# A change to a kernel

A Trainium2 kernel in raw Bass. Each change is traced through the code before it is run; then its result is given, and at the end why.

## The inputs

From the reference program:

~~~python
D_MODEL = 1024
BATCH = 1
SEQ = 1024
DEPTH = 1
D_RNN = 512
N_RNN_BLOCKS = 8
RNN_BLOCK = D_RNN // N_RNN_BLOCKS
CONV_WIDTH = 4
LRU_C = 8.0
N_HEADS = 8
HEAD_DIM = 64
D_ATTN = N_HEADS * HEAD_DIM
N_IDX_HEADS = 8
IDX_DIM = 64
MAX_TOPK = 256
Q_BLOCK = 128
D_MIX = D_RNN + D_ATTN
SPLITS = (D_RNN, D_RNN, D_ATTN, HEAD_DIM, HEAD_DIM, D_ATTN, N_IDX_HEADS * IDX_DIM, IDX_DIM, N_IDX_HEADS)
D_IN = sum(SPLITS)
EPS = 1e-6
kernel_name = "hymba_rglru_dsa_adaln_block"
_drawn_inputs = setup_inputs
def setup_inputs(seed: int = 0) -> dict:
    key = jax.random.key(seed)
    ks = jax.random.split(key, 16)
    f32 = jnp.float32
    x = jax.random.normal(ks[0], (BATCH, SEQ, D_MODEL), f32)
    c = jax.random.normal(ks[1], (BATCH, D_MODEL), f32)
    norm_g = 1.0 + 0.02 * jax.random.normal(ks[2], (DEPTH, D_MODEL), f32)
    ada_w = jax.random.normal(ks[3], (DEPTH, D_MODEL, 3 * D_MODEL), f32) * (0.5 * D_MODEL ** -0.5)
    ada_b = 0.02 * jax.random.normal(ks[4], (DEPTH, 3 * D_MODEL), f32)
    w_in = jax.random.normal(ks[5], (DEPTH, D_MODEL, D_IN), f32) * (D_MODEL ** -0.5)
    conv_w = jax.random.normal(ks[6], (DEPTH, CONV_WIDTH, D_RNN), f32) * (CONV_WIDTH ** -0.5)
    conv_b = 0.02 * jax.random.normal(ks[7], (DEPTH, D_RNN), f32)
    lru_wx = jax.random.normal(ks[8], (DEPTH, N_RNN_BLOCKS, RNN_BLOCK, RNN_BLOCK), f32) * (RNN_BLOCK ** -0.5)
    lru_bx = 0.02 * jax.random.normal(ks[9], (DEPTH, D_RNN), f32)
    lru_wa = jax.random.normal(ks[10], (DEPTH, N_RNN_BLOCKS, RNN_BLOCK, RNN_BLOCK), f32) * (RNN_BLOCK ** -0.5)
    lru_ba = 0.02 * jax.random.normal(ks[11], (DEPTH, D_RNN), f32)
    a_c = jax.random.uniform(ks[12], (DEPTH, D_RNN), f32, 0.9, 0.999)
    a0 = a_c ** (1.0 / LRU_C)
    lru_a = jnp.log(a0) - jnp.log1p(-a0)
    w_out = jax.random.normal(ks[13], (DEPTH, D_MIX, D_MODEL), f32) * (D_MIX ** -0.5)
    final_g = 1.0 + 0.02 * jax.random.normal(ks[14], (D_MODEL,), f32)
    return {"x": x, "c": c, "norm_g": norm_g, "ada_w": ada_w, "ada_b": ada_b, "w_in": w_in,
            "conv_w": conv_w, "conv_b": conv_b, "lru_wx": lru_wx, "lru_bx": lru_bx,
            "lru_wa": lru_wa, "lru_ba": lru_ba, "lru_a": lru_a, "w_out": w_out, "final_g": final_g}
def setup_inputs(seed=0):
    import zlib
    import numpy as np
    out = dict(_drawn_inputs(seed))
    spreads = {}
    factors = {'norm_g': 8.0, 'conv_b': 3.405, 'lru_bx': 39.484, 'lru_ba': 41.867, 'final_g': 8.875}
    for name, (base, spread) in spreads.items():
        noise = np.random.default_rng([zlib.crc32(name.encode()), seed]).standard_normal(out[name].shape)
        drawn = base * np.exp(spread * noise) if base else spread * noise
        out[name] = __import__('jax').numpy.asarray(drawn.astype(out[name].dtype))
    for name, factor in factors.items():
        out[name] = (out[name] * factor).astype(out[name].dtype)
    return out
~~~

## The kernel

This version passes the check below. Parts that the changes do not touch are left out, as marked.

~~~python
from contextlib import ExitStack
import concourse.bass as bass
from concourse import mybir
F32 = mybir.dt.float32
F32R = mybir.dt.float32r
BF16 = mybir.dt.bfloat16
F16 = mybir.dt.float16
I32 = mybir.dt.int32
P = 128
S = 1024
D = 1024
KC = D // P
NT = S // P
HALF = 512
HD = 64
NH = 8
D_RNN = 512
CT = D_RNN // P
CONV = 4
LRU_C = 8.0
TOPK = 256
EPS = 1e-6
BIG = 3.0e38
MOD_GROUPS = [(0, 3), (3, KC)]
SEARCH_BITS = 31
COL = dict(xr=0, gr=512, q=1024, kv=1536, ga=1664, qi=2176, kiwi=2688)
D_IN = 2760
TILES = [("kiwi", 0, 72)] + [("qi", p, P) for p in range(4)]
for _ct in range(CT):
    TILES += [("xr", _ct, P), ("gr", _ct, P)]
TILES += [("gate", 0, P), ("kv", 0, P)] + [("q", p, P) for p in range(4)] + [("ga", p, P) for p in range(4)]
NJ = len(TILES)
J = {(kind, n): j for j, (kind, n, _) in enumerate(TILES)}
STEPS = {j: 1 if t[0] == "gate" else KC for j, t in enumerate(TILES)}
SLAB = {}
for _j, (_kind, _n, _w) in enumerate(TILES):
    if _kind != "gate":
        SLAB[_j] = len(SLAB)
SLAB_TILE = {w: j for j, w in SLAB.items()}
NW = len(SLAB)
PICK = [7, 6, 5, 4, 3, 2]
ACT_COLS = 3
PAIRS = ((7, 2), (6, 3), (5, 4))
UNITS = [(i, h) for h in range(NH) for a, b in PAIRS for i in (a, b)]
def keys_of(i):
    return (i + 1) * P
SCORE_OFF = {i: sum(keys_of(t) for t in range(2, i)) for i in range(2, NT)}
BIAS_OFF = {i: sum(keys_of(t) for t in range(i)) for i in range(NT)}
RAW_KINDS = ("kiwi", "qi", "ga", "kv", "q")
RAW_USE = [j for j, t in enumerate(TILES) if t[0] in RAW_KINDS]
EVAC = {j: n for n, j in enumerate(j for j, t in enumerate(TILES) if t[0] not in ("xr", "gr"))}
HALVES = [j for j in RAW_USE if TILES[j][0] != "ga"]
QS = [j for j in RAW_USE if TILES[j][0] in ("qi", "q")]
ATT = [1, 0, 4, 7, 6, 5, 3, 2]
LAG_T = 1
LAG_PV = LAG_T + 2
LAG_O = LAG_T + 3
LAG_Y = LAG_T + 10
LAG_OUT = LAG_T + 12
LAST_STEP = 64 + LAG_OUT
MASK_AT = {4 * c + 1: c for c in range(ACT_COLS)}
WO_START = 5
OUT_START = 20
PIECES = {g: [2 * (g - OUT_START), 2 * (g - OUT_START) + 1] for g in range(OUT_START, 2 * OUT_START - LAG_OUT)}
PIECES.update({g: [g - LAG_OUT] for g in range(2 * OUT_START - LAG_OUT, LAST_STEP)})
HEAD_UNITS = 2 * len(PICK)
FIRST_US = 46.0
SPLIT_US = 3.9
COUNT_A_US = (1.35, 1.25, 1.15)
COUNT_US = (1.0, 0.87, 0.74)
OWN_US = 0.55
UPDATE_US = 0.44
MASK_ORDER = (3, 4, 5, 0, 1, 2)
def stages():
    work = {}
    def add(engine, event, us, rank, *after):
        work[event] = (engine, us, rank, [a if isinstance(a[0], tuple) else (a, 0.1) for a in after])
    raw_use = [j for j, t in enumerate(TILES) if t[0] in RAW_KINDS]
    stacks = [j for j, t in enumerate(TILES) if t[0] in ("qi", "q")]
    for j, (kind, n, _) in enumerate(TILES):
        w = SLAB.get(j)
        for k in range(STEPS[j]):
            need = []
            if k == 0:
                need.append(("split", w) if w is not None else ("gacc", KC - 1))
                if j >= 2:
                    before = TILES[j - 2][:2]
                    need.append({"xr": ("conv", before[1], 3), "gr": ("grm", before[1])}.get(before[0], ("evac", j - 2)))
            if j or k:
                need.append((("kstep", j, k - 1) if k else ("kstep", j - 1, STEPS[j - 1] - 1), 0.0))
            add("PE", ("kstep", j, k), 1.8 if kind == "gate" else 1.37, 10, *need)
        done = (("kstep", j, STEPS[j] - 1), 0.2)
        rnn_free = [("yr", c) for c in range(CT) if J["gr", c] < j]
        if kind not in ("xr", "gr"):
            need = [done] + (rnn_free[-1:] if kind in RAW_KINDS else [])
# ... lines 96 to 124 left out
        if kind == "gr":
# ... lines 126 to 129 left out
            for g in (0, 1):
                before = ("sig", c, 0) if g else ("sig", c - 1, 1) if c else ("relu", len(UNITS) - 2)
                add("PE", ("gates", c, g), 1.9, 1, (("conv", c, 3), 0.3), before)
            add("ACT", ("sig", c, 0), 1.2, 2, ("gates", c, 0), ("stack", J["qi", 3]), *([("rnn", c - 1, 3)] if c else []))
            add("ACT", ("sig", c, 1), 1.2, 2, ("gates", c, 1), *([("rnn", c - 1, 3)] if c else []))
            add("POOL", ("pool_gx", c), 2.5, 2, ("sig", c, 0))
            add("ACT", ("decay", c), 3.7, 2, (("sig", c, 1), 0.0), *([("rnn", c - 1, 4)] if c else []))
            add("ACT", ("root", c), 2.4, 2, (("decay", c), 0.0))
            for step, (us, after) in enumerate(((1.3, [("root", c)]), (1.3, [("root", c)]), (0.8, []), (1.3, [("pool_gx", c)]), (2.3, []))):
                add("DVE", ("rnn", c, step), us, 3, *after, *([(("rnn", c, step - 1), 0.1)] if step else []))
            add("POOL", ("yr", c), 2.5, 2, ("rnn", c, 4), ("grm", c))
    for w in range(NW):
        need = [("split", w - 2)] if w >= 2 else []
        if w >= 3:
            need.append((("load", w - 1), 0.0))
        add("SP", ("load", w), 0.7, 2, *need)
        need = [(("load", w), 5.0)]
        if w >= 2:
            need.append(("kstep", SLAB_TILE[w - 2], KC - 1))
        add("POOL", ("split", w), SPLIT_US, 5, *need)
    add("PE", ("wi",), 0.9, 1, ("evac", 0), ("kstep", 1, KC - 1))
    add("ACT", ("wi_out",), 0.3, 1, ("wi",))
    for u, (i, h) in enumerate(UNITS):
        n = keys_of(i)
        need = [(("stack", J["qi", h // 2]), 2.8), (("stack", J["kiwi", 0]), 2.8), ("wi_out",)]
        if u >= 2:
            need.append(("relu", u - 2))
        if u:
            need.append((("idx", u - 1), 0.0))
        add("PE", ("idx", u), 2 * n / 2400 + 0.06, 2, *need)
        add("ACT", ("relu", u), 0.2 + n / 1200, 1, ("idx", u), *([("sum", u - 2)] if u >= 2 else []))
        add("DVE", ("sum", u), 0.2 + n / (950 if h else 1800), 1, ("relu", u), *([(("sum", u - 1), 0.0)] if u else []))
    last = len(UNITS) - 1
    for k in range(KC):
        add("SP", ("adag", k), 0.7, 3, (("kstep", 0, k), 0.5))
        add("DVE", ("gacc", k), 1.3, 4, (("adag", k), 5.0))
    add("SP", ("gateb",), 0.7, 3, ("yr", CT - 1))
    add("PE", ("vtr",), 0.9, 1, ("evac", J["kv", 0]), ("sig", CT - 1, 1))
    add("ACT", ("vcopy",), 1.2, 2, ("vtr",))
    add("POOL", ("vlo",), 1.3, 4, ("vcopy",))
    add("POOL", ("causal",), 3.4, 1, ("sum", last))
    add("POOL", ("bias01",), 1.2, 6, ("sum", last))
    for c in range(len(PICK)):
        add("DVE", ("nonneg", c), 0.3 + keys_of(PICK[c]) / 960, 2, (("causal",), -0.5 * (len(PICK) - 1 - c)), *([(("nonneg", c - 1), 0.0)] if c else []))
    add("DVE", ("prep",), 3.5, 2, ("nonneg", len(PICK) - 1))
    add("ACT", ("sign",), 3.0, 2, (("prep",), -2.5))
    for it in range(SEARCH_BITS):
        for c in range(ACT_COLS):
            add("ACT", ("count_a", it, c), COUNT_A_US[c], 6, ("sign",), *([("update", it - 1, c)] if it else []))
            add("DVE", ("update", it, c), UPDATE_US, 1, ("count_a", it, c), ("prep",))
        for c in range(3):
            need = (("count", it, c - 1) if c else ("own", it - 1)) if c or it else ("prep",)
            add("DVE", ("count", it, c), COUNT_US[c], 6, (need, 0.0))
        add("DVE", ("own", it), OWN_US, 5, (("count", it, 2), 0.1))
    add("DVE", ("post",), 5.0, 4, *[("update", SEARCH_BITS - 1, c) for c in range(ACT_COLS)])
    add("DVE", ("own_thr",), 0.3, 4, ("own", SEARCH_BITS - 1))
    before = []
    for c in MASK_ORDER:
        n = keys_of(PICK[c])
        add("ACT", ("cmp", c), 0.5 + n / 1200, 5, ("post",) if c < ACT_COLS else ("own_thr",), *[("cmp", b) for b in before])
        if c >= ACT_COLS:
            add("DVE", ("mask", c), 1.0 + n / 280, 7, ("cmp", c), *[("mask", b) for b in before])
        before = [c]
    free = dict(PE=FIRST_US, ACT=FIRST_US, DVE=FIRST_US, POOL=0.0, SP=0.0)
    end = {}
    order = {engine: [] for engine in free}
    slots = []
    todo = list(work)
    while todo:
        ready = []
        for event in todo:
            engine, us, rank, after = work[event]
            if all(a in end for a, _ in after):
                if event[0] in ("relu", "sig") and slots[0] != event:
                    continue
                ready.append((max([free[engine]] + [end[a] + lag for a, lag in after]), rank, len(ready), event))
        first = {}
        for r in sorted(ready):
            engine = work[r[3]][0]
            if engine not in first:
                first[engine] = r
            elif r[0] <= first[engine][0]:
                first[engine] = min(first[engine], r, key=lambda x: x[1])
        start, _, _, event = min(first.values())
        engine, us = work[event][:2]
        end[event] = free[engine] = start + us
        order[engine].append(event)
        todo.remove(event)
        if event[0] == "idx":
            slots.append(("relu", event[1]))
        if event[0] == "gates":
            slots.append(("sig",) + event[1:])
        if event[0] in ("relu", "sig"):
            slots.pop(0)
    return order
ORDER = stages()
SLOT, PAIR, BEFORE = {}, {}, {}
for _o in ORDER["PE"]:
    if _o[0] in ("idx", "gates"):
        _pair = 2 + _o[1] % 2 if _o[0] == "idx" else 2
        BEFORE[_o] = max([SLOT[b] for b in SLOT if PAIR[b] == _pair], default=None)
        SLOT[_o], PAIR[_o] = len(SLOT), _pair
IDX_SLOTS = max(SLOT["idx", u] for u in range(len(UNITS))) + 1
def pt_ring():
    uses = {}
    for g in range(LAST_STEP + 1):
        if g >= LAG_Y and (g - LAG_Y) % 8 == 0 and (g - LAG_Y) // 8 < NT:
            uses["Y", (g - LAG_Y) // 8, 0] = len(uses)
        if LAG_T <= g < 64 + LAG_T:
            i = ATT[(g - LAG_T) // 8]
            for b in range((keys_of(i) + HALF - 1) // HALF):
                uses["T", g - LAG_T, b] = len(uses)
    return uses
PT_USE = pt_ring()
def use_t(use):
    return sum(what == "T" and u < use for (what, n, b), u in PT_USE.items())
def last_t(g):
    return max(u for (what, n, b), u in PT_USE.items() if what == "T" and n == g)
PT_BY_USE = {u: key for key, u in PT_USE.items()}
def layer_kernel(nc, x, small, ada_w, ada_b, w_tiles, lru_wx, lru_wa, w_out, final_g, out):
    ALU = mybir.AluOpType
    ACT = mybir.ActivationFunctionType
    X = mybir.AxisListType.X
    with ExitStack() as ctx:
        def sem(name):
            return ctx.enter_context(nc.semaphore(name))
# ... lines 256 to 258 left out
        def region(size):
            at = free[0]
            free[0] += size
            assert free[0] <= end, (free[0], end)
            return at
        def sb(name, at, shape, dt=F32):
            t = nc.alloc_sbuf_tensor_at(name, shape, dt, offset=at)
            return t
        R_H = region(65536)
        ada = [sb(f"ada{k}", R_H + 8192 * k, [P, 2048]) for k in range(KC)]
        h_hi = sb("h_hi", R_H, [P, KC, S], F32R)
        h_lo = sb("h_lo", R_H + 32768, [P, KC, S], F32R)
        wo_hi = sb("wo_hi", R_H, [P, KC, D], F32R)
        wo_raw = sb("wo_raw", R_H + 32768, [P, KC, D])
        wo_lo = sb("wo_lo", R_H + 32768, [P, KC, D], F32R)
        R_W = region(24576)
        w_raw = [sb(f"w_raw{b}", R_W + 4096 * b, [P, KC, P]) for b in range(2)]
        w_hi = [sb(f"w_hi{b}", R_W + 8192 + 4096 * b, [P, KC, P], F32R) for b in range(2)]
        w_lo = [sb(f"w_lo{b}", R_W + 16384 + 4096 * b, [P, KC, P], F32R) for b in range(2)]
        prob = [sb(f"prob{b}", R_W + 4096 * b, [P, S]) for b in range(2)]
        prob_early = sb("prob_early", R_W + 2048, [P, keys_of(1)])
        pt_hi = sb("pt_hi", R_W + 8192, [P, NT, 2, P], F32R)
        pt_lo = sb("pt_lo", R_W + 16384, [P, NT, 2, P], F32R)
        R_Q = region(32768)
        x_sb = sb("x_sb", R_Q, [P, NT, D])
        qs = sb("qs", R_Q, [P, NH, S], F32R)
        R_K = region(8192)
        key_hi = sb("key_hi", R_K, [P, S], F32R)
        key_lo = sb("key_lo", R_K + 4096, [P, S], F32R)
        R_V = region(4096)
        lru_w = sb("lru_w", R_V, [P, 2, CT, P])
        v_pair = sb("v_pair", R_V, [P, NT, P], F32R)
        R_S = region(4 * sum(keys_of(i) for i in range(2, NT)))
        score_sb = sb("score_sb", R_S, [P, sum(keys_of(i) for i in range(2, NT))])
        tie, rank = {}, {}
        for i in range(2, NT):
            tie[i] = sb(f"tie{i}", R_S + 4 * SCORE_OFF[i], [P, keys_of(i)], BF16)
            rank[i] = sb(f"rank{i}", R_S + 4 * SCORE_OFF[i] + 2 * keys_of(i), [P, keys_of(i)], F16)
        R_B = region(2 * sum(keys_of(i) for i in range(NT)))
        bias_sb = sb("bias_sb", R_B, [P, sum(keys_of(i) for i in range(NT))], BF16)
        acc = sb("acc", R_B, [P, 2 * D])
        relu_sb = [sb(f"relu{b}", R_B + 4096 * b, [P, S]) for b in range(2)]
        junk = {i: bias_sb[:, BIAS_OFF[i]:BIAS_OFF[i] + keys_of(i)] for i in range(NT)}
        R_R = region(12288)
        raw = sb("raw", R_R, [P, S])
        half_hi = sb("half_hi", R_R + 4096, [P, S], F32R)
        half_lo = sb("half_lo", R_R + 8192, [P, S], F32R)
        gate_b = sb("gate_b", R_R + 4096, [P, D])
        v_raw = sb("v_raw", R_R + 8192, [P, NT, HD])
        x_res = [sb("x_res0", R_R, [P, D]), sb("x_res1", R_S, [P, D])]
        yr_hi = [sb(f"yr_hi{b}", R_S + 4096 + 2048 * b, [P, CT, P], F32R) for b in range(2)]
        pv_sb = [sb(f"pv{b}", R_R + 4096 + 1024 * b, [P, 2, P]) for b in range(2)]
        o_sb = sb("o_sb", R_R + 6144, [P, NH * HD])
        prob_late = sb("prob_late", R_S + 12288, [P, S])
        sq_junk = sb("sq_junk", R_S + 16384, [P, HALF], BF16)[:, :]
        at = (R_R + 8192, R_S + 8192)
        ya_hi = [sb(f"ya_hi{b}", at[b], [P, 4, P], F32R) for b in range(2)]
        ya_raw = [sb(f"ya_raw{b}", at[b] + 2048, [P, 4, P]) for b in range(2)]
        ya_lo = [sb(f"ya_lo{b}", at[b] + 2048, [P, 4, P], F32R) for b in range(2)]
        R_YR = region(16384)
        R_GA = region(16384)
        xt = sb("xt", R_YR, [P, KC, S])
        ada_g = sb("ada_g", R_YR, [P, KC, D])
        yr = sb("yr", R_YR, [P, CT, S])
        yr_lo = sb("yr_lo", R_YR, [P, CT, S], F32R)
        ga = sb("ga", R_GA, [P, 4, S])
        R_G = region(4096)
        rnn = {}
        for n, name in enumerate(("gr", "xc", "th")):
            rnn[name] = sb("rnn_" + name, R_GA + 4096 * n, [P, S])
        tg = sb("tg", R_GA + 12288, [P, S])[:, :]
        for n, name in enumerate(("gx", "a", "s")):
            rnn[name] = sb("rnn_" + name, R_R + 4096 * n, [P, S])
        gate_bc = sb("gate_bc", R_G, [P, D])
        gate_acc = sb("gate_acc", R_G, [P, D])
        q_free = sb("q_free", R_Q, [P, NH, S])
        fg_bc = q_free[:, :, 0:P]
        yg = [q_free[:, 4 * n:4 * n + 4, P:2 * P] for n in range(2)]
        ident = sb("ident", region(512), [P, P])
        fold = sb("fold", region(256), [P, HD])
        sm = sb("sm", region(256), [P, 64])
        tinies = sb("tinies", region(896), [P, 224])
        used = [0]
        def tiny(n, dt=F32):
            used[0] += n
            assert used[0] <= 224
            t = tinies[:, used[0] - n:used[0]]
            return t if dt == F32 else t.bitcast(dt)
        c_act = tiny(KC)
        ss = tiny(NT)
# ... lines 349 to 356 left out
        w_idx = tiny(NT * NH)
        nK = tiny(6)
        cnt = tiny(6)
        thr = tiny(6)
        cand = tiny(6)
        neg_thr = tiny(6)
        sign = tiny(6)
        pick = tiny(6)
        miss = tiny(ACT_COLS, I32)
        negmax = tiny(3)
        rsum = tiny(NH * 2)
        rinv = tiny(2)
        ssq = tiny(4)
        pairs = [ctx.enter_context(nc.psum_tensor(f"pair{b}", [P, 2 * HALF], F32)) for b in range(4)]
        psum = [pairs[b // 2][:, (b % 2) * HALF:(b % 2 + 1) * HALF] for b in range(8)]
        proj_ps = ((0, 1), (2, 3))
        own_miss = psum[7][:, 0:len(PICK) - ACT_COLS].bitcast(I32)
        low, carry = (psum[7][:, ACT_COLS * n:ACT_COLS * (n + 1)].bitcast(I32) for n in (2, 3))
        small_in = sem("small_in")
        x_in = [sem(f"x_in{t}") for t in range(NT)]
# ... lines 377 to 385 left out
        dve_c = sem("dve_c")
# ... lines 387 to 431 left out
        counted = sem("counted")
# ... lines 433 to 435 left out
        cand_d = sem("cand_d")
# ... lines 437 to 472 left out
        def bank(b, w=HALF):
            return psum[b][:, 0:w]
        def prob_of(g):
            return (prob[0], prob[1], prob_late if g >= 16 else prob_early)[g % 3]
        def f32(ap):
            return ap.bitcast(F32)
        block = ctx.enter_context(nc.Block())
        @block.sync
        def _(sp):
            def load_slab(w):
                kind, n, width = TILES[SLAB_TILE[w]]
                c0 = COL[kind] + n * P
                if w >= 2:
                    sp.wait_ge(w_split, w - 1)
                src = w_tiles[:, KC * c0:KC * (c0 + width)].rearrange("p (k c) -> p k c", k=KC)
                sp.dma_start(w_raw[w % 2][:, :, 0:width], src).then_inc(w_in_s[w % 2], 16)
            sp.dma_start(sm[:, :], small).then_inc(small_in, 16)
            for t in range(NT):
# ... lines 491 to 500 left out
            for o in ORDER["SP"]:
                if o[0] == "load" and o[1] >= 2:
                    load_slab(o[1])
                if o[0] == "stack":
# ... lines 505 to 510 left out
                    else:
                        even, odd = 2 * n, 2 * n + 1
                        for dst, src in ((qs[0:64, even, :], half_hi[0:64, :]), (qs[64:128, even, :], half_lo[0:64, :]),
                                         (qs[64:128, odd, :], half_hi[64:128, :]), (qs[0:64, odd, :], half_lo[64:128, :])):
                            sp.dma_start(f32(dst), f32(src)).then_inc(stacked, 16)
                if o[0] == "adag":
                    k = o[1]
                    sp.wait_ge(h_lo_ok, k + 1)
                    sp.dma_start(ada_g[:, k, :], ada_w[k * P:(k + 1) * P, 2 * D:3 * D]).then_inc(adag_in[k], 16)
                if o[0] == "gateb":
                    sp.wait_ge(rnn_done, CT)
                    sp.dma_start(gate_b[:, :], ada_b[2 * D:3 * D].rearrange("(a d) -> a d", a=1)
                                 .partition_broadcast(P)).then_inc(gateb_in, 16)
            sp.wait_ge(proj_done, NJ)
            for m in range(KC):
                sp.dma_start(wo_raw[:, m, :], w_out[m * P:(m + 1) * P, :]).then_inc(wo_in[m], 16)
            sp.wait_ge(bias_ok, len(PICK))
            sp.wait_ge(ga_ok, 4)
            for ti in range(2):
# ... lines 530 to 547 left out
        def _(pool):
            chained = [0]
            def link(ins):
                chained[0] += 1
                ins.then_inc(pool_c, 1)
                pool.wait_ge(pool_c, chained[0])
# ... lines 554 to 564 left out
            def split_slab(w):
                pool.wait_ge(w_in_s[w % 2], 16 * (w // 2 + 1))
                width = TILES[SLAB_TILE[w]][2]
                if w >= 2:
                    pool.wait_ge(proj_done, SLAB_TILE[w - 2] + 1)
                src, hi, lo = (t[w % 2][:, :, 0:width] for t in (w_raw, w_hi, w_lo))
                link(nc.gpsimd.tensor_scalar(hi, src, 1.0, 0.0, ALU.mult, ALU.add))
                nc.gpsimd.tensor_tensor(lo[:, 0:4, :], src[:, 0:4, :], f32(hi)[:, 0:4, :], ALU.subtract)
                nc.gpsimd.tensor_tensor(lo[:, 4:8, :], src[:, 4:8, :], f32(hi)[:, 4:8, :], ALU.subtract).then_inc(w_split, 1)
            def causal(i):
                d = score_sb[:, SCORE_OFF[i] + i * P:SCORE_OFF[i] + keys_of(i)]
                nc.gpsimd.affine_select(out=d, in_=d, compare_op=ALU.is_ge, fill=-BIG, base=0,
                                        pattern=[[-1, P]], channel_multiplier=1).then_inc(masked, 1)
# ... lines 578 to 603 left out
            for o in ORDER["POOL"]:
# ... lines 605 to 608 left out
                if o[0] == "causal":
                    pool.wait_ge(summed, len(UNITS))
                    for i in PICK:
                        causal(i)
                if o[0] == "bias01":
                    pool.wait_ge(summed, len(UNITS))
                    for i in (0, 1):
                        b = bias_sb[:, BIAS_OFF[i]:BIAS_OFF[i] + keys_of(i)]
# ... lines 617 to 619 left out
                if o[0] == "pool_gx":
                    gx = rnn["gx"][:, :]
                    pool.wait_ge(slot_free, SLOT["gates", o[1], 0] + 1)
                    nc.gpsimd.tensor_tensor(gx, gx, rnn["xc"][:, :], ALU.mult).then_inc(gx_ok, 1)
                if o[0] == "yr":
                    ct = o[1]
                    pool.wait_ge(rnn_dve, 5 * ct + 5)
                    pool.wait_ge(grm_ok, ct + 1)
                    nc.gpsimd.tensor_tensor(yr[:, ct, :], yr[:, ct, :], rnn["gr"][:, :], ALU.mult).then_inc(rnn_done, 1)
                if o[0] == "vlo":
                    pool.wait_ge(v_evac, 1)
# ... lines 631 to 634 left out
            def split_yr(ti):
                i = ATT[ti]
                pool.wait_ge(yr_hi_ok, ti + 1)
                t = slice(i * P, (i + 1) * P)
                nc.gpsimd.tensor_tensor(yr_lo[:, :, t], yr[:, :, t], f32(yr_hi[ti % 2][:, :, :]), ALU.subtract).then_inc(yr_ok, 1)
# ... lines 640 to 660 left out
        def _(act):
# ... lines 662 to 674 left out
            for k in range(KC):
                act.wait_ge(h_full, k + 1)
                nc.scalar.activation(h_hi[:, k, :], xt[:, k, :], ACT.Copy).then_inc(h_hi_ok, 1)
            def evacuate(j):
                kind, n, width = TILES[j]
                act.wait_ge(proj_done, j + 1)
                src = pairs[j % 2]
                if kind in RAW_KINDS:
                    r = RAW_USE.index(j)
                    if r:
                        last = RAW_USE[r - 1]
                        if TILES[last][0] == "ga":
                            act.wait_ge(ga_ok, TILES[last][1] + 1)
                        else:
                            act.wait_ge(halves_ok, HALVES.index(last) + 1)
                    if kind == "qi" and n == 0:
                        act.wait_ge(wi_ps, 1)
                    if kind == "q" and n == 0:
                        act.wait_ge(v_ps, 1)
                        act.wait_ge(gate_ok, 1)
                if kind in RAW_KINDS and J["gr", 0] < j:
                    act.wait_ge(rnn_done, CT)
                if kind == "kv":
                    act.wait_ge(slot_done, IDX_SLOTS)
                if kind in ("qi", "q"):
                    act.wait_ge(stacked, 64 * QS.index(j))
                dst = gate_bc if kind == "gate" else raw
                if kind == "kv":
                    nc.scalar.activation(key_hi[0:64, :], src[0:64, :], ACT.Copy, scale=-1.0)
                    nc.scalar.activation(raw[0:64, :], src[0:64, :], ACT.Copy, scale=-1.0)
                    ins = nc.scalar.activation(raw[64:128, :], src[64:128, :], ACT.Copy)
                elif kind == "ga":
                    nc.scalar.activation(ga[:, n, :], src[:, :], ACT.Copy)
                    ins = nc.scalar.activation(raw[:, :], src[:, :], ACT.Tanh, scale=0.5)
                else:
                    if kind == "kiwi":
                        nc.scalar.activation(key_hi[0:64, :], src[0:64, :], ACT.Copy)
                    if kind == "qi":
                        nc.scalar.activation(half_hi[:, :], src[:, :], ACT.Copy)
                    ins = nc.scalar.activation(dst[0:width, :], src[0:width, :], ACT.Copy)
                ins.then_inc(evac_done, 1)
            def search(it, c):
                if it:
                    act.wait_ge(cand_a, ACT_COLS * (it - 1) + c + 1)
                elif c == 0:
                    act.wait_ge(prep_ok, 1)
                    act.wait_ge(signed, ACT_COLS)
                i = PICK[c]
                nc.scalar.activation(junk[i], score_sb[:, SCORE_OFF[i]:SCORE_OFF[i] + keys_of(i)], ACT.Sign,
                                     bias=cand[:, c:c + 1], scale=-1.0, accum_out=cnt[:, c:c + 1]).then_inc(count_a, 1)
            relus = 0
            for o in ORDER["ACT"]:
                if o[0] == "evac":
                    evacuate(o[1])
                if o[0] == "wi_out":
# ... lines 730 to 740 left out
                if o[0] == "sig":
# ... lines 742 to 746 left out
                    act.wait_ge(slot_done, SLOT["gates", ct, g] + 1)
                    dst = rnn["gx"] if g == 0 else rnn["a"]
                    nc.scalar.activation(dst[:, :], pairs[2][:, :], ACT.Sigmoid,
                                         bias=sm[:, 52 + 4 * g + ct:53 + 4 * g + ct]).then_inc(slot_free, 1)
                if o[0] == "silu":
# ... lines 752 to 757 left out
                if o[0] == "decay":
                    ct = o[1]
                    act.wait_ge(slot_free, SLOT["gates", ct, 1] + 1)
                    act.wait_ge(rnn_dve, 5 * ct)
                    nc.scalar.activation(rnn["th"][:, :], rnn["a"][:, :], ACT.Tanh, scale=cst[:, 12 + ct:13 + ct]).then_inc(act_rnn, 1)
                    act.wait_ge(act_rnn, 3 * ct + 1)
                    nc.scalar.activation(rnn["a"][:, :], rnn["a"][:, :], ACT.Exp, scale=cst[:, 8 + ct:9 + ct]).then_inc(act_rnn, 1)
                if o[0] == "root":
                    nc.scalar.activation(rnn["s"][:, :], rnn["th"][:, :], ACT.Sqrt).then_inc(act_rnn, 1)
                if o[0] == "sign":
                    act.wait_ge(sign_ok, 1)
# ... lines 769 to 789 left out
            def yr_half(ti):
                i = ATT[ti]
                if ti >= 2:
                    act.wait_ge(out_ps, 2 * (ti - 1))
                nc.scalar.activation(yr_hi[ti % 2][:, :, :], yr[:, :, i * P:(i + 1) * P], ACT.Copy).then_inc(yr_hi_ok, 1)
            act.wait_ge(rnn_done, CT)
            for g in range(LAST_STEP + 1):
                if g == OUT_START - 4:
                    act.wait_ge(bias_ok, len(PICK))
                    yr_half(0)
                    yr_half(1)
# ... lines 801 to 856 left out
        def _(dve):
            chained = [0]
            def link(ins):
                chained[0] += 1
                ins.then_inc(dve_c, 1)
                dve.wait_ge(dve_c, chained[0])
# ... lines 863 to 887 left out
            for k in range(KC):
                dve.wait_ge(ada_in[k], 16)
                for n, (g0, g1) in enumerate(MOD_GROUPS):
# ... lines 891 to 894 left out
                    else:
                        dve.wait_ge(acc_ok, len(MOD_GROUPS) * (k - 1) + n + 1)
                        nc.vector.scalar_tensor_tensor(v_acc, v_ada, c_act[:, k:k + 1], v_acc, ALU.mult, ALU.add).then_inc(acc_ok, 1)
            dve.wait_ge(xt_act, 2 * KC)
# ... lines 899 to 906 left out
                if k:
                    dve.wait_ge(h_hi_ok, k)
                    nc.vector.tensor_tensor(h_lo[:, k - 1, :], xt[:, k - 1, :], f32(h_hi[:, k - 1, :]), ALU.subtract).then_inc(h_lo_ok, 1)
            dve.wait_ge(h_hi_ok, KC)
            nc.vector.tensor_tensor(h_lo[:, KC - 1, :], xt[:, KC - 1, :], f32(h_hi[:, KC - 1, :]), ALU.subtract).then_inc(h_lo_ok, 1)
            def cols(c, t):
                return t[:, c:c + 1]
            def scores(c):
                return score_sb[:, SCORE_OFF[PICK[c]]:SCORE_OFF[PICK[c]] + keys_of(PICK[c])]
            def prepare():
                dve.wait_ge(dve_c, chained[0])
                link(nc.vector.tensor_scalar(pick[:, :], cnt[:, :], 0.0, None, ALU.is_ge))
                nc.vector.tensor_scalar(sign[:, :], pick[:, :], 2.0, -1.0, ALU.mult, ALU.add).then_inc(sign_ok, 1)
                for c in range(len(PICK)):
                    n = keys_of(PICK[c])
                    ins = nc.vector.tensor_scalar(cols(c, nK), cols(c, pick), float(n - 2 * TOPK + 1), -float(n - TOPK + 1), ALU.mult, ALU.add)
                link(ins)
                for c in range(ACT_COLS):
                    nc.vector.tensor_scalar(cols(c, lim), cols(c, nK), 2.0, float(keys_of(PICK[c])), ALU.mult, ALU.add)
                nc.vector.memset(cand[:, :].bitcast(I32), 1 << 30).then_inc(prep_ok, 1)
                dve.wait_ge(sign_ok, 1)
                for c in range(ACT_COLS, len(PICK)):
                    ins = nc.vector.tensor_scalar(scores(c), scores(c), cols(c, sign), None, ALU.mult)
                link(ins)
            def count(c):
                nc.vector.tensor_scalar(junk[PICK[c]], scores(c), cols(c, cand), cols(c, nK), ALU.is_ge, ALU.add,
                                        accum_out=cols(c, cnt)).then_inc(counted, 1)
            own = slice(ACT_COLS, len(PICK))
            icand = cand[:, :].bitcast(I32)
            def bit(it):
                return 1 << (SEARCH_BITS - 1 - it)
            def update(it, c):
                dve.wait_ge(count_a, ACT_COLS * it + c + 1)
                nc.vector.tensor_scalar(cols(c, miss), cols(c, cnt), cols(c, lim), float(bit(it)), ALU.is_gt, ALU.mult).then_inc(miss_a, 1)
                dve.wait_ge(miss_a, ACT_COLS * it + c + 1)
                nc.vector.tensor_scalar(icand[:, c:c + 1], cols(c, miss), bit(it) >> 1, icand[:, c:c + 1],
                                        ALU.bitwise_xor, ALU.bitwise_xor).then_inc(cand_a, 1)
            def narrow_own(it):
                dve.wait_ge(counted, 3 * it + 3)
                nc.vector.tensor_scalar(own_miss, cnt[:, own], 0.0, float(bit(it)), ALU.is_lt, ALU.mult).then_inc(miss_d, 1)
                dve.wait_ge(miss_d, it + 1)
                nc.vector.scalar_tensor_tensor(icand[:, own], own_miss, bit(it) >> 1, icand[:, own],
                                               ALU.bitwise_xor, ALU.bitwise_xor).then_inc(cand_d, 1)
            def own_threshold():
                dve.wait_ge(cand_d, SEARCH_BITS)
                nc.vector.scalar_tensor_tensor(neg_thr[:, own], cand[:, own], -1.0, sign[:, own], ALU.mult, ALU.mult).then_inc(own_thr_ok, 1)
            def settle():
                high = poly[:, 0:3].bitcast(I32)
                act_cols = slice(0, ACT_COLS)
                found = cand[:, act_cols].bitcast(I32)
                dve.wait_ge(cand_a, ACT_COLS * SEARCH_BITS)
                nc.vector.tensor_scalar(low, found, 0xFFFF, None, ALU.bitwise_and)
                link(nc.vector.tensor_scalar(high, found, 16, None, ALU.logical_shift_right))
# ... lines 960 to 964 left out
                link(nc.vector.tensor_tensor(thr[:, act_cols].bitcast(I32), high, low, ALU.bitwise_or))
                for c in range(ACT_COLS):
                    ins = nc.vector.tensor_scalar(junk[PICK[c]], scores(c), cols(c, thr), cols(c, nK),
                                                  ALU.is_ge, ALU.add, accum_out=cols(c, cnt))
                link(ins)
                link(nc.vector.scalar_tensor_tensor(thr[:, act_cols], cnt[:, act_cols], 0.0, thr[:, act_cols], ALU.is_ge, ALU.mult))
                nc.vector.tensor_tensor(cand[:, act_cols], thr[:, act_cols], cand[:, act_cols], ALU.max).then_inc(thr_ok, 1)
                dve.wait_ge(thr_ok, 1)
                nc.vector.scalar_tensor_tensor(neg_thr[:, act_cols], cand[:, act_cols], -1.0, sign[:, act_cols], ALU.mult, ALU.mult).then_inc(thr_ok, 1)
            def mask(c):
                i = PICK[c]
                n = keys_of(i)
                t = bias_sb[:, BIAS_OFF[i]:BIAS_OFF[i] + n]
                dve.wait_ge(compared, MASK_ORDER.index(c) + 1)
                link(nc.vector.tensor_scalar(tie[i][:, :], t, 0.0, None, ALU.is_equal))
                link(nc.vector.tensor_tensor_scan(rank[i][:, :], tie[i][:, :], tie[i][:, :], float(2 * n - 4 * TOPK), ALU.add, ALU.add))
                link(nc.vector.tensor_scalar(cols(c, nK), rank[i][:, n - 1:n], 0.5, cols(c, cnt), ALU.mult, ALU.subtract))
                link(nc.vector.scalar_tensor_tensor(tie[i][:, :], rank[i][:, :], cols(c, nK), t, ALU.is_gt, ALU.is_gt))
                nc.vector.tensor_scalar(t, tie[i][:, :], BIG, None, ALU.mult).then_inc(bias_ok, 1)
            dve.wait_ge(wi_ok, 1)
            sums = 0
            for o in ORDER["DVE"]:
                if o[0] == "conv":
                    ct, t = o[1:]
                    xc, src = rnn["xc"], pairs[J["xr", ct] % 2]
                    if t == 0:
                        dve.wait_ge(proj_done, J["xr", ct] + 1)
                        if ct:
                            dve.wait_ge(gx_ok, ct)
                        nc.vector.tensor_scalar(xc[:, :], src[:, :], sm[:, 35 + 4 * ct:36 + 4 * ct], sm[:, 48 + ct:49 + ct],
                                                ALU.mult, ALU.add).then_inc(conv_ok, 1)
                    else:
                        dve.wait_ge(conv_ok, CONV * ct + t)
                        nc.vector.scalar_tensor_tensor(xc[:, t:], src[:, 0:S - t], sm[:, 35 - t + 4 * ct:36 - t + 4 * ct], xc[:, t:],
                                                       ALU.mult, ALU.add).then_inc(conv_ok, 1)
                if o[0] == "grm":
                    ct = o[1]
                    dve.wait_ge(silu_ok, ct + 1)
                    if ct:
                        dve.wait_ge(rnn_done, ct)
                    nc.vector.tensor_tensor(rnn["gr"][:, :], pairs[J["gr", ct] % 2][:, :], tg, ALU.mult).then_inc(grm_ok, 1)
                if o[0] == "gacc":
                    k = o[1]
                    dve.wait_ge(adag_in[k], 16)
                    if k == 0:
                        nc.vector.tensor_scalar(gate_acc[:, :], ada_g[:, k, :], c_act[:, k:k + 1], None, ALU.mult).then_inc(gacc_ok, 1)
                    else:
                        dve.wait_ge(gacc_ok, k)
                        nc.vector.scalar_tensor_tensor(gate_acc[:, :], ada_g[:, k, :], c_act[:, k:k + 1], gate_acc[:, :], ALU.mult, ALU.add).then_inc(gacc_ok, 1)
                if o[0] == "nonneg":
                    c = o[1]
                    dve.wait_ge(masked, c + 1)
                    dve.wait_ge(dve_c, chained[0])
                    nc.vector.tensor_scalar(junk[PICK[c]], scores(c), 0.0, -float(TOPK), ALU.is_ge, ALU.add,
                                            accum_out=cols(c, cnt)).then_inc(dve_c, 1)
                    chained[0] += 1
                if o[0] == "prep":
                    prepare()
                if o[0] == "update":
                    update(o[1], o[2])
                if o[0] == "count":
                    if o[1] and o[2] == 0:
                        dve.wait_ge(cand_d, o[1])
                    count(ACT_COLS + o[2])
                if o[0] == "own":
                    narrow_own(o[1])
                if o[0] == "own_thr":
                    own_threshold()
                if o[0] == "post":
                    settle()
                if o[0] == "mask":
                    mask(o[1])
                if o[0] == "sum":
                    i, h = UNITS[o[1]]
                    n = keys_of(i)
                    dve.wait_ge(slot_free, SLOT["idx", o[1]] + 1)
                    dst = score_sb[:, SCORE_OFF[i]:SCORE_OFF[i] + n]
                    w = w_idx[:, i * NH + h:i * NH + h + 1]
                    src = relu_sb[sums % 2][:, 0:n]
                    if h == 0:
                        nc.vector.tensor_scalar(dst, src, w, 0.0, ALU.mult, ALU.add).then_inc(summed, 1)
                    else:
                        dve.wait_ge(summed, sums - len(PICK) + 1)
                        nc.vector.scalar_tensor_tensor(dst, src, w, dst, ALU.mult, ALU.add).then_inc(summed, 1)
                    sums += 1
                if o[0] == "rnn":
                    ct, step = o[1:]
                    th, a, sq = (rnn[name][:, :] for name in ("th", "a", "s"))
                    if step == 0:
                        dve.wait_ge(act_rnn, 3 * ct + 3)
# ... lines 1055 to 1060 left out
                    if step == 3:
                        dve.wait_ge(gx_ok, ct + 1)
                        dve.wait_ge(rnn_dve, 5 * ct + 2)
                        nc.vector.tensor_tensor(sq, sq, rnn["gx"][:, :], ALU.mult).then_inc(rnn_dve, 1)
                    if step == 4:
                        dve.wait_ge(rnn_dve, 5 * ct + 4)
                        nc.vector.tensor_tensor_scan(yr[:, ct, :], th, sq, 0.0, ALU.mult, ALU.add).then_inc(rnn_dve, 1)
            dve.wait_ge(bias01_ok, 2)
            for g in range(LAST_STEP + 1):
                if g < 64:
                    i = ATT[g // 8]
                    n = keys_of(i)
                    if g == 16:
                        dve.wait_ge(bias_ok, len(PICK))
                    dve.wait_ge(att_ps, g + 1)
                    if g >= 3:
# ... lines 1077 to 1099 left out
                if g >= LAG_Y and (g - LAG_Y) % 8 == 0 and (g - LAG_Y) // 8 < NT:
# ... lines 1101 to 1107 left out
                    if ti == 1:
                        dve.wait_ge(bias_ok, len(PICK))
                    nc.vector.tensor_tensor(ya_raw[ti % 2][:, :, :], psum[use % 2][:, :].rearrange("p (c q) -> p c q", q=P),
                                            ga[:, :, i * P:(i + 1) * P], ALU.mult).then_inc(ya_mul, 1)
# ... lines 1112 to 1144 left out
        def _(pe):
# ... lines 1146 to 1156 left out
            for g, (g0, g1) in enumerate(MOD_GROUPS):
                pe.wait_ge(acc_ok, len(MOD_GROUPS) * (KC - 1) + g + 1)
                for n in [*range(g0, g1), *range(KC + g0, KC + g1)]:
                    ins = nc.tensor.matmul(psum[7 - g][:, n:n + 1], acc[:, n * P:(n + 1) * P], ones[:, :], start=True, stop=True)
# ... lines 1161 to 1198 left out
            for o in ORDER["PE"]:
# ... lines 1200 to 1206 left out
                if o[0] == "vtr":
                    pe.wait_ge(evac_done, EVAC[J["kv", 0]] + 1)
                    pe.wait_ge(slot_free, len(SLOT))
                    for t in range(NT):
                        ins = nc.tensor.transpose(psum[4][:, t * HD:(t + 1) * HD], raw[64:128, t * P:(t + 1) * P], ident[64:128, 64:128])
# ... lines 1212 to 1237 left out
            def wait_pt_free(use):
                what, n, _ = PT_BY_USE[use - 2]
                if what == "T":
                    pe.wait_ge(t_lo, use_t(use - 2) + 1)
                else:
                    pe.wait_ge(ya_mul, n + 1)
# ... lines 1244 to 1246 left out
            for g in range(LAST_STEP + 1):
# ... lines 1248 to 1304 left out
                if LAG_T <= g < 64 + LAG_T:
                    i = ATT[(g - LAG_T) // 8]
                    if g == LAG_T:
                        pe.wait_ge(evac_done, len(EVAC))
                    pe.wait_ge(exp_ok, g - LAG_T + 1)
                    for b in range((keys_of(i) + HALF - 1) // HALF):
# ... lines 1311 to 1325 left out
def kernel(**inputs):
# ... lines 1327 to 1329 left out
    a = {k: np.asarray(v) for k, v in inputs.items()}
    def cols(v):
        return v.reshape(-1, P).T
    w3 = a["w_in"][0].reshape(KC, P, D_IN).transpose(1, 0, 2)
# ... lines 1334 to 1345 left out
    args = [nc.dram_tensor(f"in_{k}", v.shape, mybir.dt.from_np(v.dtype), kind="ExternalInput").ap() for k, v in arrays.items()]
    out = nc.dram_tensor("out", (S, D), F32, kind="ExternalOutput").ap()
# ... lines 1348 to 1351 left out
~~~

## The check

Each version is built for the chip and then run in the instruction-level simulator with its race detector on. The run must end, and the outputs must be finite and agree with the reference within bounds. A version can fail by a data race, a semaphore race, a deadlock, NaN or inf, wrong values, a read of memory that it has not written, or a refusal by the build. The simulator fills memory that was never written with NaN and refuses most reads of bytes that still belong to an earlier tile.

## Change 1, to the kernel above

~~~diff
--- before.py
+++ after.py
@@ -6,6 +6,7 @@
 BF16 = mybir.dt.bfloat16
 F16 = mybir.dt.float16
 I32 = mybir.dt.int32
+U16 = mybir.dt.uint16
 P = 128
 S = 1024
 D = 1024
@@ -23,6 +24,7 @@
 BIG = 3.0e38
 MOD_GROUPS = [(0, 3), (3, KC)]
 SEARCH_BITS = 31
+TOP_BITS = 15
 COL = dict(xr=0, gr=512, q=1024, kv=1536, ga=1664, qi=2176, kiwi=2688)
 D_IN = 2760
 TILES = [("kiwi", 0, 72)] + [("qi", p, P) for p in range(4)]
@@ -181,6 +183,7 @@
             need = (("count", it, c - 1) if c else ("own", it - 1)) if c or it else ("prep",)
             add("DVE", ("count", it, c), COUNT_US[c], 6, (need, 0.0))
         add("DVE", ("own", it), OWN_US, 5, (("count", it, 2), 0.1))
+    work["rnn", CT - 1, 4][3].append((("own", TOP_BITS - 1), 0.0))
     add("DVE", ("post",), 5.0, 4, *[("update", SEARCH_BITS - 1, c) for c in range(ACT_COLS)])
     add("DVE", ("own_thr",), 0.3, 4, ("own", SEARCH_BITS - 1))
     before = []
@@ -320,6 +323,7 @@
         xt = sb("xt", R_YR, [P, KC, S])
         ada_g = sb("ada_g", R_YR, [P, KC, D])
         yr = sb("yr", R_YR, [P, CT, S])
+        junk_top = sb("junk_top", R_YR + 4096 * (CT - 1), [P, S], BF16)
         yr_lo = sb("yr_lo", R_YR, [P, CT, S], F32R)
         ga = sb("ga", R_GA, [P, 4, S])
         R_G = region(4096)
@@ -928,8 +932,16 @@
                 for c in range(ACT_COLS, len(PICK)):
                     ins = nc.vector.tensor_scalar(scores(c), scores(c), cols(c, sign), None, ALU.mult)
                 link(ins)
-            def count(c):
-                nc.vector.tensor_scalar(junk[PICK[c]], scores(c), cols(c, cand), cols(c, nK), ALU.is_ge, ALU.add,
+                for c in range(ACT_COLS, len(PICK)):
+                    top = scores(c).bitcast(U16).rearrange("p (n h) -> p n h", h=2)[:, :, 1]
+                    ins = nc.vector.tensor_copy(junk[PICK[c]].bitcast(U16), top)
+                link(ins)
+            def count(it, c):
+                if it < TOP_BITS:
+                    dst, src = junk_top[:, 0:keys_of(PICK[c])], junk[PICK[c]]
+                else:
+                    dst, src = junk[PICK[c]], scores(c)
+                nc.vector.tensor_scalar(dst, src, cols(c, cand), cols(c, nK), ALU.is_ge, ALU.add,
                                         accum_out=cols(c, cnt)).then_inc(counted, 1)
             own = slice(ACT_COLS, len(PICK))
             icand = cand[:, :].bitcast(I32)
@@ -1025,7 +1037,7 @@
                 if o[0] == "count":
                     if o[1] and o[2] == 0:
                         dve.wait_ge(cand_d, o[1])
-                    count(ACT_COLS + o[2])
+                    count(o[1], ACT_COLS + o[2])
                 if o[0] == "own":
                     narrow_own(o[1])
                 if o[0] == "own_thr":
~~~

### Trace

1. The hunks in order.
   - `U16` is a new dtype name.
   - `TOP_BITS = 15` is a new constant.
   - `stages()` appends `("own", 14)` as a predecessor of `("rnn", 3, 4)`.
   - `junk_top` is a BF16 `[P, S]` name at `R_YR + 12288`, 2048 bytes long. No region grows.
   - `prepare()` gains three `tensor_copy` instructions, from strided U16 views of `scores(3..5)` to `junk[4]`, `junk[3]`, `junk[2]`, plus one more `link`.
   - `count` takes `it`. For `it < 15` it reads `junk` and writes `junk_top`; after that it keeps the old operands.
   - The call site passes `o[1]`.

2. Schedule edit. `work[event]` is `(engine, us, rank, list)`, so `[3]` is the list. The entry `(("own", 14), 0.0)` has the (event, lag) form the loop unpacks. Both keys exist, since the line follows the loop over `SEARCH_BITS`. Does this make a cycle? `own 14` needs counts, `prep`, `nonneg`, `causal`, `sum 47`, then idx and relu units. These need `wi_out`, stacks for `qi` and `kiwi`, and `slots` order. A `sig` may stand ahead of a relu in `slots`, but `sig(3, g)` asks for `rnn(2, 3)`, and nothing there asks for `rnn(3, 4)`. The printed users of `rnn(3, 4)` are `yr 3`, then `gateb` and the later raw evacuations, none of them ahead of a search event. `ORDER` therefore stays a topological order for the printed edges. Lines 96 to 124 are left out and are not guessed at.

3. Delay of `rnn(3, 4)`. It reads `th` at `R_GA + 8192` and `sq` at `R_R + 8192`. Could something overwrite them in the longer gap? ACT evacuation of kinds after `J["gr", 0]` executes `act.wait_ge(rnn_done, CT)`, and `rnn_done` reaches 4 only after POOL multiplies row 3. The gate tile goes to `gate_bc` in `R_G`. `gate_b` in `R_R` is loaded after `sp.wait_ge(rnn_done, CT)`. There is no channel 4 to rewrite `th` or `s`. Both inputs survive.

4. Numbers of the search. `cand` starts at `1 << 30`, and `bit(it) = 1 << (30 - it)`.
   - Trip 0 compares with 0x40000000. On a miss, `own_miss` holds bit 30, so the xor gives 0x20000000; on a hit it gives 0x60000000.
   - Trip 7 tests bit 23.
   - Trip 14 tests bit 16, so `cand` has sixteen zero low bits.
   - `narrow_own(14)` then sets bit 15, and trip 15 reads the full scores.
   
   The boundary is exact.

5. Does the truncated value compare alike? For a nonnegative score, clearing the low 16 bits cannot cross a candidate whose low 16 bits are zero, so `is_ge` agrees. For a negative score the top half is negative or -0.0, while `cand` is positive with at least bit 16 set: both forms give false. The fill -3e38 truncates to a finite value of either sign after the `sign` product. Counts are equal in every trip below 15. `cnt` still starts from `nK`, and `accum_out` is unchanged.

6. The copies. `scores(c)` viewed as U16 has 2n elements; `h=2`, index 1 takes the high half of each little-endian word. Sizes are n = 640, 512, 384, matching `junk[4]`, `junk[3]`, `junk[2]`. U16 to U16 stays below 2^24, exact in the fp32 datapath. All operands are in SBUF at 2-byte aligned addresses, which the Trainium skill on SBUF alignment allows. The sign product is linked before the copies, and `link(ins)` on the last copy waits before the first count. The VectorE queue is strict FIFO, so the last completion covers the earlier copies. Bytes are written before their first read.

7. Does anything overwrite `junk[4]`, `junk[3]`, `junk[2]` during trips 0 to 14? They lie inside `bias_sb`, shared with `relu_sb` and `acc`. `causal` waits `summed` at 48, so every relu buffer was consumed before `nonneg`. ACT's search writes `junk[7]`, `junk[6]`, `junk[5]`. POOL's `bias01` writes indices 0 and 1. The `cmp` events for 3 to 5 come after `own_thr`, hence after trip 30. From trip 15, `count` writes `junk` again, after `dve.wait_ge(cand_d, 15)`, which follows the trip-14 reads. Earlier contents are closed too: `prepare` begins by waiting on `dve_c` for the last `nonneg`.

8. `junk_top` occupies the first 2048 bytes of `yr[:, 3, :]`; at most 1280 are used. Earlier owners are `xt[:, 3]` and `ada_g[:, 3]`. DVE waited `h_hi_ok` at KC, so ACT's reads of `xt` are complete. `gacc 3` waits its DMA and reads the row; `gacc 4` waits `gacc_ok` at 4. Could a count precede `gacc 3`? The adag loads follow the `kiwi` ksteps, before any `qi` stack, while the search needs all 48 sums. The greedy order puts `gacc` in the idle DVE time before then. This was estimated from the start times, not from a printed order, so a little risk remains.

9. The later owner is `rnn(3, 4)`, which writes row 3 in full. The new predecessor puts it after `own 14` on DVE, and that event waits `counted` at 45, the completion of the last `junk_top` write. POOL reads row 3 only after `rnn_dve` at 20. Printed names in rnn steps use `th`, `a`, `sq`; steps 0 to 2 are partly left out. No printed writer touches row 3 in between.

10. Within one trip the three counts write `junk_top` back to back, with no wait, where each used to have its own range. Is that a race? Nobody reads these bytes, and all three are on VectorE. The Trainium skill on VectorE states that after each op the next one does not start until the pipe empties, and warns that this is no fence for a read after a write. The hazard here is write after write on one FIFO queue with dead data, which that warning does not cover. `counted` receives three increments from one engine and is waited only at 3, 6 and so on, so no semaphore ambiguity arises. How strictly the detector treats such a pair remains the main doubt.

11. Semaphore arithmetic. The extra `link` raises `chained[0]` by one and waits at once; later waits use the running count. `cand_d`, `miss_d` and `counted` keep their per-trip totals. `prep_ok` is raised before the copies, but of the scores and `junk` ACT's search touches only `scores(0..2)` and `junk[7..5]`, so its early start is disjoint from the copies.

12. Weighing: no certain fault was found. The riskiest new access is `junk_top` over row 3 of `yr`; it is closed by the appended predecessor together with `dve.wait_ge(counted, 3 * it + 3)`. The unwaited writes of step 10 are the remaining possibility, as a reported race. The forecast is a pass.

Verdict before the run: it passes the check (chance of passing: 81 in 100).

### Result

The version failed with a data race.

~~~text
RaceCondition: Single-core race (core 0)
WRITE(junk_top_119) without proper synchronization with prior op WRITE(junk_top_119) which is DVE instruction #152, but this WRITE is only synchronized with DVE instructions through #151.
Prior Instruction I-2258 : DVE TensorScalarPtr wait:S[dve_c]>=32 out=[dt.bfloat16@junk_top_119_set:[[1024, 128], [1, 640]], dt.float32@tinies_135_set+148:[[224, 128], [1, 1]]] in=[dt.bfloat16@bias_sb_92_set+1280:[[4608, 128], [1, 640]], dt.float32@tinies_135_set+160:[[224, 128], [1, 1]], dt.float32@tinies_135_set+142:[[224, 128], [1, 1]]] op0=AluOpType.is_ge reverse0=False op1=AluOpType.add reverse1=False apply_transpose=False is_tensor_scalar_addr=False is_scalar_tensor_tensor=False is_tensor_tensor_scan=False negate_second_output=False  update:S[counted]++1
Current Instruction I-2259 : DVE TensorScalarPtr out=[dt.bfloat16@junk_top_119_set:[[1024, 128], [1, 512]], dt.float32@tinies_135_set+149:[[224, 128], [1, 1]]] in=[dt.bfloat16@bias_sb_92_set+768:[[4608, 128], [1, 512]], dt.float32@tinies_135_set+161:[[224, 128], [1, 1]], dt.float32@tinies_135_set+143:[[224, 128], [1, 1]]] op0=AluOpType.is_ge reverse0=False op1=AluOpType.add reverse1=False apply_transpose=False is_tensor_scalar_addr=False is_scalar_tensor_tensor=False is_tensor_tensor_scan=False negate_second_output=False  update:S[counted]++1
~~~

## Trying a fix

Step 10 names this pair but dismisses it: I-2258 writes 640 columns of `junk_top`, I-2259 its first 512, with no wait between; DVE is synchronized only through #151, not #152. `dst` in `count` needs disjoint ranges, as `junk` had, or a wait per count; ranges fit row 3.

~~~diff
--- before.py
+++ after.py
@@ -324,5 +324,5 @@
         ada_g = sb("ada_g", R_YR, [P, KC, D])
         yr = sb("yr", R_YR, [P, CT, S])
-        junk_top = sb("junk_top", R_YR + 4096 * (CT - 1), [P, S], BF16)
+        junk_top = sb("junk_top", R_YR + 4096 * (CT - 1), [P, 2 * S], BF16)
         yr_lo = sb("yr_lo", R_YR, [P, CT, S], F32R)
         ga = sb("ga", R_GA, [P, 4, S])
@@ -939,5 +939,6 @@
             def count(it, c):
                 if it < TOP_BITS:
-                    dst, src = junk_top[:, 0:keys_of(PICK[c])], junk[PICK[c]]
+                    i = PICK[c]
+                    dst, src = junk_top[:, BIAS_OFF[i]:BIAS_OFF[i] + keys_of(i)], junk[i]
                 else:
                     dst, src = junk[PICK[c]], scores(c)
~~~

The three ranges become columns 1280 to 1920, 768 to 1280 and 384 to 768, disjoint within a trip; `cand_d` orders successive trips. The widened tensor is 4096 bytes, exactly row 3 of `yr`. New risk: bytes beyond the first 1280 now meet older `xt` and `ada_g` accesses and the later scan, with the same ordering as the first 1280. A left-out access to row 3 could still collide, so a pass is likely rather than certain. Chance of passing: 88 in 100.

The patched version passed the check.

The pass confirms that disjoint columns cure the reported overlap, and that the wider use of row 3 draws no report against another owner in the simulator; the patched version was not run on a chip. It adds no wait and gives up no part of the change. No other printed place needs the same mend.

## Why change 1 failed

The deciding rule comes from the message: for this detector, a second VectorE write to the same bytes needs a wait or an explicit drain that covers the first, although both are on one engine. Before the change the same unwaited counts wrote `junk[PICK[c]]`, three disjoint ranges of `bias_sb`. A chip would likely not be harmed by this pair: nothing printed reads `junk_top`, the `accum_out` columns differ, and `rnn(3, 4)` overwrites the row only after the `counted` waits.

The trace in hindsight. Step 10 found the exact pair, "the three counts write `junk_top` back to back, with no wait", and then argued it away because the data is dead and the queue is FIFO, keeping only a doubt about the detector. Neither removes a write-after-write for that detector. The step also used only part of the VectorE page, which adds that a next op that is not held starts earlier, so the emptying pipe is no general ordering.

The code gave the hint. `prepare`, `narrow_own` and `update` all wait between dependent DVE instructions. Comparing the three `dst` ranges of one trip, 0:640, 0:512 and 0:384, showed the overlap.

Step 12 then ranked the `yr` row as the riskiest access, although its later owner was already closed by step 9. Step 8 left the order against `gacc 3` as an estimate from start times. The patched version keeps `junk_top` in that row and passed, so the order held in the schedule as built. The counts in steps 4, 6, 7 and 9 hold when recounted.

To carry over. When a change sends the throwaway outputs of neighbouring VectorE instructions into one shared buffer, check that their ranges are disjoint or that a wait or an explicit drain that covers the earlier write stands between them; otherwise this race detector reports the overlap even if nobody reads the bytes.
